# A change to a kernel

A Trainium2 kernel in raw Bass. Each change is traced through the code before it is run; then its result is given, and at the end why.

## The inputs

From the reference program:

~~~python
D_MODEL = 1024
BATCH = 1
SEQ = 128
DEPTH = 2
DEC_BATCH = 1
DEC_SEQ = 256
PAST_LEN = 128
GRID_W = 64
N_RG = (DEPTH + 1) // 2
N_GLA = DEPTH // 2
N_ADA = 6
EPS = 1e-6
D_RNN = D_MODEL
CONV_W = 4
CONV_LEFT = 2
RG_BLOCKS = 16
RG_BW = D_RNN // RG_BLOCKS
RG_C = 8.0
GLA_HEADS = 4
GLA_DK = D_MODEL // 2 // GLA_HEADS
GLA_DV = D_MODEL // GLA_HEADS
GLA_QK = GLA_HEADS * GLA_DK
GLA_V = GLA_HEADS * GLA_DV
GLA_RANK = 16
GLA_TAU = 16.0
GLA_CHUNK = 64
GLA_IN = 2 * GLA_QK + 2 * GLA_V + 2 * GLA_RANK
PEER_HEADS = 8
PEER_NKEYS = 128
PEER_N = PEER_NKEYS * PEER_NKEYS
PEER_DKEY = 256
PEER_HALF = PEER_DKEY // 2
PEER_TOPK = 16
PEER_BLOCK = 128
kernel_name = 'hybrid_rglru_gla_peer_diffusion_step'
~~~

The reference program's inputs, by name, type and shape:

~~~text
x_prompt: float32 [1, 128, 1024]
x_sample: float32 [1, 256, 1024]
state_rglru: float32 [1, 1, 2, 1024]
state_gla: float32 [1, 1, 2, 4, 128, 256]
c: float32 [1, 1024]
c_ctx: float32 [1024]
norm1_g: float32 [2, 1024]
norm2_g: float32 [2, 1024]
ada_w: float32 [2, 1024, 6144]
ada_b: float32 [2, 6144]
peer_wq: float32 [2, 1024, 2048]
peer_k1: float32 [2, 8, 128, 128]
peer_k2: float32 [2, 8, 128, 128]
peer_u: float32 [2, 16384, 1024]
peer_v: float32 [2, 16384, 1024]
rg_w_in: float32 [1, 1024, 2048]
rg_conv_w: float32 [1, 4, 1024]
rg_conv_b: float32 [1, 1024]
rg_wa: float32 [1, 2, 16, 64, 64]
rg_ba: float32 [1, 2, 1024]
rg_wi: float32 [1, 2, 16, 64, 64]
rg_bi: float32 [1, 2, 1024]
rg_lambda: float32 [1, 2, 1024]
rg_w_out: float32 [1, 1024, 1024]
gla_w_in: float32 [1, 1024, 3104]
gla_w_alpha: float32 [1, 2, 16, 512]
gla_b_alpha: float32 [1, 2, 512]
gla_norm_g: float32 [1, 1024]
gla_w_out: float32 [1, 1024, 1024]
final_norm_g: float32 [1024]
~~~

## The kernel

This version passes the check below. Parts that the changes do not touch are left out, as marked.

~~~python
from contextlib import ExitStack
import concourse.bass as bass
from concourse import mybir
P = 128
D = 1024
C = D // P
TP, TS = 128, 256
T = TP + TS
NT = T // P
DEPTH = 2
NMOD = 6
GRID_W = 64
ROWS = TS // GRID_W
EPS_COL = 0
SLABS = 4
SW = 256
PAD_L, PAD_R = 2, 1
WX = T + PAD_L + PAD_R
WPAD = WX + PAD_L + PAD_R
S0 = TP + PAD_L + PAD_R
HEADS, DK, DV = 4, 128, 256
CH = 64
NCH = T // CH
RANK = 16
TAU = 16.0
PH, NK, TOPK = 8, 128, 16
NEXP = NK * NK
NB = NT * PH
US, VS, DS = 8, 12, 8
RG_C = 8.0
GELU_C = 0.7978845608028654
AW = 3120
NEG = -3.0e38
F32 = mybir.dt.float32
U32 = mybir.dt.uint32
ALU = mybir.AluOpType
ACT = mybir.ActivationFunctionType
AX_X = mybir.AxisListType.X
V_COND, V_N1, V_N2, V_ADAB = 0, 16, 32, 48
V_CW, V_CB, V_BA, V_BI, V_LAM, V_H0, V_BAL, V_GNG, V_FG, V_EPS, V_END = (
    144, 176, 184, 200, 216, 232, 248, 256, 264, 272, 273)
SEQ = [("ada", j) for j in range(8)]
_ada = iter(range(8, 48))
for _j in range(4):
    SEQ += [("rg_in", _j)] + [("ada", next(_ada)) for _ in range(4)]
SEQ += [("ada", next(_ada)) for _ in range(8)]
for _j in range(4, 8):
    SEQ += [("rg_in", _j)] + [("ada", next(_ada)) for _ in range(4)]
SEQ += [("rg_out", _j) for _j in range(4)]
PLACE = {item: k for k, item in enumerate(SEQ)}
_more = PLACE["rg_out", 0]
SLOT = [k % (SLABS + 2) if k < _more else 2 + (k - _more) % SLABS for k in range(len(SEQ))]
TURN = [SLOT[:k].count(SLOT[k]) for k in range(len(SEQ))]
BEFORE = [max([i for i in range(k) if SLOT[i] == SLOT[k]], default=None) for k in range(len(SEQ))]
BLOCKS = []
for _l in range(DEPTH):
    BLOCKS += [(_l, _h, _t) for _h in range(PH) for _t in (1, 2)] + [(_l, _h, 0) for _h in range(PH)]
NBLK = len(BLOCKS)
class Stream:
    def __init__(self, tag, w, a, n, rot, rot_end):
        self.tag, self.w, self.a, self.n = tag, w, a, n
        self.nt, self.nch = n // P, n // CH
        self.G = 512 // n
        self.ng = C // self.G
        self.steps = 3 if w else 2
        heads = range(HEADS)
        uses = [("t", i, "V", self.G) for i in range(self.ng)] + [("n", 0, "A", 1), ("z", 0, "V", 1)]
        uses += [("l", i, "A", self.G) for i in range(self.ng)] + [("q", i, "A", 1) for i in range(self.ng)]
        uses += [("v", i, "V", 1) for i in heads] + [("g", i, "A", 1) for i in range(self.ng)]
        uses += [("kt", i, "A", 1) for i in range(2 * self.nt)] + [("at", i, "V", 1) for i in range(self.nt)]
        plan = ["u0", "o0", "u1", "m0", "o1", "u2", "m1", "o2", "u3", "m2", "o3", "m3"]
        for step in plan:
            h = int(step[1])
            if step[0] == "u":
                uses += [("u", (h, i), "V", 1) for i in range(2 * self.steps)]
            else:
                uses += [(step[0], h, "A", 2 if step[0] == "o" else 1)]
        uses += [("w", i, "V", self.G) for i in range(self.ng)] + [("n", 1, "A", 1)]
        uses += [("x", i, "A", 1) for i in range(2 * self.nt)]
        end = [("T", i, "V", self.G) for i in range(self.ng)] + [("n", 2, "A", 1)]
        self.bank, self.k, self.by, self.at, self.back = {}, {}, {}, {}, {}
        count, last = {"A": 0, "V": 0}, {}
        for k, (name, i, eng, incs) in enumerate(uses + end):
            banks = rot if k < len(uses) else rot_end
            b = banks[(k if k < len(uses) else k - len(uses)) % len(banks)]
            key = (name, i)
            self.k[key], self.bank[key], self.by[key], self.at[key] = k, b, eng, count[eng]
            self.back[key] = last.get(b)
            count[eng] += incs
            last[b] = (eng, count[eng])
            if k == len(uses) - 1:
                self.mixed = dict(count)
        self.stages = [("wal", 0), ("acc", 0)] + [("t", i) for i in range(self.ng)] + [("n", 0), ("n1", 0), ("n2", 0), ("z", 0)]
        self.stages += [("l", i) for i in range(self.ng)] + [("q", i) for i in range(self.ng)] + [("ls", 0)]
        self.stages += [("v", i) for i in heads] + [("cs", 0)] + [("g", i) for i in range(self.ng)] + [("e", 0), ("k3", 0)]
        self.stages += [("kt", i) for i in range(2 * self.nt)] + [("at", i) for i in range(self.nt)]
        for step in plan:
            h = int(step[1])
            self.stages += [("u", (h, i)) for i in range(2 * self.steps)] if step[0] == "u" else [(step[0], h)]
        self.stages += [("w", i) for i in range(self.ng)]
        self.stages += [("n", 1), ("n1", 1), ("n2", 1)] + [("x", i) for i in range(2 * self.nt)]
        self.final = [("acc", 1)] + [("T", i) for i in range(self.ng)] + [("n", 2), ("y", 0)]
STREAMS = [Stream("P", 0, 0, TP, (0, 1), (0, 1)), Stream("S", 1, TP, TS, (2, 3, 4, 5, 6, 7), (2, 3, 4, 5))]
PROMPT, SAMPLE = STREAMS
JOINT = 2
ON = {"PE": ("t", "n", "z", "l", "q", "v", "g", "kt", "at", "u", "o", "m", "w", "x", "T"),
      "ACT": ("wal", "acc", "t", "w", "T", "n", "n2", "l", "ls", "q", "e", "g", "kt", "o", "m", "x"),
      "DVE": ("wal", "t", "T", "w", "n1", "z", "cs", "v", "k3", "at", "u", "m", "y")}
SPECIAL = (16, 17, 18, 19, 20, 21, 22, 23, 24, 25, 40, 41)
AT = {
    "PE": {
        2: [256, 256, 256, 256, 260, 267, 268, 268, 268, 268, 268, 268, 268, 268, 268, 268, 268, 268, 268, 268,
            268, 268, 277, 277, 277, 277, 277, 277, 277, 277, 277, 277, 277, 287, 289, 289, 289, 289, 289, 289,
            289, 289, 289, 289, 289, 289, 289, 289, 289, 289, 289, 289, 289, 289, 289, 289, 289, 289, 289, 290,
            294, 294, 294, 294, 297, 304, 304, 304, 304, 640, 640, 640, 640, 644],
        3: [384, 384, 389, 394, 397, 397, 398, 401, 404, 404, 406, 406, 410, 416, 422, 422, 422, 422, 425, 436,
            436, 438, 438, 439, 439, 446, 452, 452, 452, 453, 453, 454, 454, 454, 454, 455, 468, 468, 468, 470,
            471, 485, 491, 499, 504, 504, 768, 768, 768],
        8: [0, 0, 26, 27, 58, 59, 90, 91, 122, 123, 154, 155, 308, 309, 311, 312, 314, 315, 324, 325, 401, 401,
            436, 436, 468, 468, 499, 499, 532, 533, 535, 536, 539, 540, 601, 602, 608, 608, 644, 644, 660, 661,
            676, 677],
    },
    "ACT": {
        2: [1, 289, 289, 290, 299, 300, 302, 305, 307, 307, 307, 307, 307, 312, 312, 312, 312, 312, 312, 312,
            312, 312, 321, 321, 321, 321, 335, 335, 335, 335, 335, 335, 335, 336, 340, 340, 340, 341, 345, 348,
            352, 352, 352, 352, 721, 721, 733, 734, 734, 734],
        3: [352, 433, 433, 446, 447, 449, 451, 451, 458, 461, 461, 469, 478, 478, 484, 484, 502, 518, 518, 520,
            520, 536, 538, 539, 556, 570, 571, 572, 577, 577, 864, 864, 864, 864],
        8: [1, 37, 37, 73, 73, 109, 109, 145, 145, 181, 181, 217, 356, 357, 359, 361, 361, 373, 374, 459, 461,
            499, 500, 535, 536, 569, 571, 607, 608, 609, 611, 613, 613, 685, 685, 685, 685, 733, 734, 751, 752,
            769, 770, 787],
    },
    "DVE": {
        2: [0, 329, 337, 339, 339, 339, 346, 359, 359, 359, 359, 359, 359, 364, 377, 379, 379, 379, 379, 379,
            379, 379, 379, 379, 379, 379, 379, 379, 379, 379, 379, 379, 379, 379, 379, 379, 379, 379, 379, 379,
            379, 379, 379, 384, 387, 390, 397, 399, 809, 820, 820, 820, 821],
        3: [399, 488, 500, 500, 509, 520, 521, 522, 524, 524, 540, 543, 560, 560, 561, 563, 565, 574, 580, 580,
            580, 580, 580, 580, 580, 581, 600, 600, 600, 603, 603, 620, 624, 640, 640, 959, 959, 959],
        9: [40, 80, 120, 160, 200, 240, 280, 319, 399, 417, 760, 760],
    },
}
def pieces(engine, slots):
    todo = {3 - w: [(w, name, i) for name, i in STREAMS[w].stages + STREAMS[w].final if name in ON[engine]] for w in range(2)}
    if engine != "DVE":
        todo[8] = [(w, name, h) for w in (JOINT, 1, 0) for h in range(2 if w == JOINT else 0, PH) for name in ("pq", "ps")]
    else:
        todo[9] = [(None, "tops", g) for g in SPECIAL]
    table = [[] for _ in range(slots)]
    for k in sorted(todo):
        for at, piece in zip(AT[engine][k], todo[k], strict=True):
            table[at].append(piece)
    return table
ACT_SLOTS, DVE_SLOTS = 18, 20
QUERY_AT = {JOINT: 0, 1: PH, 0: 2 * PH}
STAGES = {"PE": pieces("PE", NBLK * TOPK + 1), "ACT": pieces("ACT", ACT_SLOTS * NBLK + 1),
          "DVE": pieces("DVE", DVE_SLOTS * NBLK + 1)}
class Chain:
    def __init__(self, eng, sem):
        self.eng, self.sem, self.n = eng, sem, 0
    def mark(self, ins):
        self.n += 1
        ins.then_inc(self.sem, 1)
        return self.n
    def need(self, n):
        self.eng.wait_ge(self.sem, n)
    def __call__(self, ins):
        self.need(self.mark(ins))
def build(nc, x_t, pos_t, vecs, ident_d, mask_d, iota_d, keys_t, ada_w, peer_wq, peer_u, peer_v, rg_w_in,
          rg_wa, rg_wi, rg_w_out, gla_w_in, w_alpha, state_gla, gla_w_out, y_t, st_rg, st_gla):
    ctx = ExitStack()
    with ctx:
        def sb(name, shape, dt=F32):
            return ctx.enter_context(nc.sbuf_tensor(name, shape, dt))
        sems = {}
        def sem(name):
            if name not in sems:
                sems[name] = ctx.enter_context(nc.semaphore(name))
            return sems[name]
        xT = sb("xT", [P, C, T])
        big = sb("big", [P, 44224])
        vec = sb("vec", [P, V_END])
        ident = sb("ident", [P, P])
        ones = sb("ones", [P, P])
        zrow = sb("zrow", [1, P])
        iota16 = sb("iota16", [P, TOPK])
        cond = sb("cond", [P, C, 2])
        mods_of = [sb(f"mods{i}", [P, NMOD * C, 2]) for i in range(DEPTH)]
        gs_of = [sb(f"gs{i}", [P, 2, C, 2]) for i in range(DEPTH)]
        sd = sb("sd", [P, T])
        rstd = sb("rstd", [P, T])
        lamv = sb("lamv", [P, 5, 2 * C])
        dec4 = sb("dec4", [P, 2 * C])
        ndec8 = sb("ndec8", [P, 2 * C])
        rgfin = sb("rgfin", [P, 2, C])
        wz = sb("wz", [P, C, 2 * RANK])
        small = sb("small", [P, 2 * T + 2 * HEADS * NCH])
        def part(at, size):
            return big[:, at:at + size]
        def chunks(a):
            return a.rearrange("p (c t) -> p c t", c=C)
        slab = [part(31936 + i * C * SW, C * SW).rearrange("p (c n) -> p c n", c=C) for i in range(SLABS + 2)]
        hT, gate_br = chunks(part(0, C * T)), chunks(part(3072, C * T))
        xpad = chunks(part(6144, C * WPAD))
        xr = chunks(part(9264, C * WX))
        g_a = [chunks(part(12360, C * WX)), chunks(part(21648, C * WX))]
        g_i = [chunks(part(15456, C * WX)), chunks(part(24744, C * WX))]
        g_b = [chunks(part(18552, C * WX)), chunks(part(6144, C * WX))]
        sq, xn = chunks(part(21648, C * T)), chunks(part(18552, C * T))
        bd_flat = part(27840, 4 * C * P)
        bd = bd_flat.rearrange("p (k c m) -> p k c m", k=4, c=C)
        pos_buf = part(3072, C * TS)
        ada_rows = small[:, 0:512]
        mask = small[:, 256:768].bitcast(U32)
        ubuf = [part(i * D, D) for i in range(US)]
        vbuf = [part((US + i) * D, D) for i in range(VS)]
        glab = slab[4:6]
        B = [part(21504 + 2048 * i, 2048) for i in range(9)]
        Q = [B[2][:, 0:D], B[2][:, D:2 * D], B[6][:, 0:D], B[6][:, D:2 * D], B[7][:, 0:D], B[7][:, D:2 * D], B[8][:, 0:D],
             B[8][:, D:2 * D], part(20480, D)]
        xtok0 = part(20480, 3 * D)
        hP0 = chunks(part(25088, C * T))
        PROMPT.xtok = [xtok0[:, 0:D], Q[3]]
        SAMPLE.xtok = [xtok0[:, D:3 * D], B[3]]
        PROMPT.hP, SAMPLE.hP = chunks(Q[2]), chunks(B[0])
        pkeys = [part(28160, 2048), B[4]]
        wq = {JOINT: part(30208, 2048), 1: B[5], 0: B[5]}
        qT = {JOINT: [part(32256 + T * i, T) for i in range(2)], 1: [B[1][:, i * TS:(i + 1) * TS] for i in range(2)],
              0: [Q[6][:, i * TP:(i + 1) * TP] for i in range(2)]}
        def score_slots(a, nt):
            return [[a[:, (2 * s + half) * nt * NK:(2 * s + half + 1) * nt * NK].rearrange("p (t k) -> p t k", t=nt)
                     for half in range(2)] for s in range(2)]
        scores_at = {JOINT: score_slots(part(23552, 1536), NT), 1: score_slots(B[1][:, 512:1536], 2),
                     0: score_slots(Q[6][:, 256:768], 1)}
        def mixer_memory(s, arrays, attm, s0):
            n = s.n
            s.sq, s.xn, s.hT, s.vtok, s.silu, s.qk, s.la, s.labs, s.bc, s.qin, s.kin = arrays
            s.sq, s.xn, s.hT, s.silu, s.oT = (chunks(a) for a in (s.sq, s.xn, s.hT, s.silu, s.bc))
            s.vtok = s.vtok.rearrange("p (t v) -> p t v", t=s.nt)
            s.kst, s.kst_tok = s.labs, s.qk.rearrange("p (d t f) -> p d t f", d=2, t=s.nt)
            s.state = [a[:, 0:2 * s.steps * DV].rearrange("p (d n v) -> p d n v", d=2, n=s.steps)
                       for a in (s.la, s.kin)]
# ... lines 242 to 277 left out
        def kept(g):
            layer, h, t = BLOCKS[g]
            return 4 + h if t == 0 else g % 4
        psum = ctx.enter_context(nc.psum_tensor("psum", [P, 8 * 512], F32))
# ... lines 282 to 292 left out
        SEG = [(0, TP), (TP, T)]
        LOADS = []
        for todo in STAGES["PE"]:
            for w, name, i in todo:
                if name in ("q", "g", "w"):
                    per = STREAMS[w].G // 2
                    base = {"q": 0, "g": 8, "w": 12}[name]
                    LOADS += [(w, name, i, base + i * per + j) for j in range(per)]
                elif name == "v":
                    LOADS += [(w, name, i, 4 + i)]
                elif name == "pq":
                    LOADS += [(w, name, i, None)]
        GLAB = [(w, name, i, m) for w, name, i, m in LOADS if m is not None]
        GLAB_AT = {(w, m): k for k, (w, name, i, m) in enumerate(GLAB)}
        block = ctx.enter_context(nc.Block())
        @block.sync
        def _(sp):
            def wait_used(k):
                name, j = SEQ[k]
                if name == "ada":
                    sp.wait_ge(sem("ada_used"), j + 1)
                else:
                    sp.wait_ge(sem(name + "_mm"), 2 * j + 2)
            sources = {"rg_in": rg_w_in[0], "rg_out": rg_w_out[0]}
            def stream(first, end):
                for k in range(first, end):
                    name, j = SEQ[k]
                    w = ada_w[j // 24] if name == "ada" else sources[name]
                    n = j % 24 if name == "ada" else (j + 4) % 8 if name == "rg_in" else j
                    if BEFORE[k] is not None:
                        wait_used(BEFORE[k])
                    sp.dma_start(slab[SLOT[k]][:, :, :],
                                 w.rearrange("(c p) n -> p c n", p=P)[:, :, n * SW:(n + 1) * SW]
                                 ).then_inc(slab_in[SLOT[k]], 16)
            def queries(w, h):
                src = peer_wq[0 if w == JOINT else 1].rearrange("(c p) n -> p c n", p=P)
                sp.dma_start(wq[w].rearrange("p (c n) -> p c n", c=C), src[:, :, h * SW:(h + 1) * SW]).then_inc(wq_in, 16)
            def mixer_slab(k):
                w, name, i, m = GLAB[k]
                src, n = (gla_w_out[0], m - 12) if m >= 12 else (gla_w_in[0, :, 0:3 * D], m)
                if k >= 2:
                    uw, uname, ui, um = GLAB[k - 2]
                    sp.wait_ge(sem(STREAMS[uw].tag + "mm"), STREAMS[uw].k[uname, ui] + 1)
                sp.dma_start(glab[k % 2], src.rearrange("(c p) n -> p c n", p=P)[:, :, n * SW:(n + 1) * SW]
                             ).then_inc(glab_in[k % 2], 16)
# ... lines 338 to 341 left out
            sp.wait_ge(sem("ada_used"), 48)
            queries(JOINT, 0)
            sp.wait_ge(sem("q_mm"), 2)
            queries(JOINT, 1)
            sp.wait_ge(sem("rg_fin"), 1)
            sp.dma_start(st_rg, rgfin[:, :, :]).then_inc(sem("st_rg_out"), 16)
# ... lines 348 to 370 left out
        def _(pool):
# ... lines 372 to 377 left out
            for g, (layer, h, t) in enumerate(BLOCKS):
                if t == 0:
                    pool.wait_ge(sem("idx_p"), PH * layer + h + 1)
                else:
                    pool.wait_ge(sem("idx_s"), 2 * PH * layer + 2 * h + t)
                rows = idx[kept(g)]
                for j in range(TOPK):
# ... lines 385 to 398 left out
        def _(act):
# ... lines 400 to 419 left out
            def rows(group):
                act.wait_ge(sem("ada_used"), 8 * (group + 1))
                if group:
                    act.wait_ge(sem("ada_cols"), group)
                act.activation(ada_rows, bank[5 + group % 3], ACT.Copy).then_inc(sem("ada_rows"), 1)
            def squares(n):
                for c in range(C):
                    act.wait_ge(sem("x_ev"), C * n + c + 1)
                    act.activation(sq[:, c, :], xT[:, c, :], ACT.Square).then_inc(sem("sq_ready"), 1)
            def deviation(n):
                act.wait_ge(sem("ss_ready"), n + 1)
                act.activation(sd[:, :], bank[4][:, 0:T], ACT.Sqrt, scale=1.0 / D,
                               bias=vec[:, V_EPS:V_EPS + 1]).then_inc(sem("sd_ready"), 1)
            def modulate(n):
                act.wait_ge(sem("gs_ready"), n + 1)
                for c in range(C):
                    if c % 2 == 0:
                        act.wait_ge(sem("xn_ready"), 4 * n + c // 2 + 1)
                    for s, (a, b) in enumerate(SEG):
                        act.activation((hP0 if n else hT)[:, c, a:b], xn[:, c, a:b], ACT.Identity,
                                       scale=gs_of[0][:, n, c, s:s + 1], bias=mods_of[0][:, 3 * n * C + c, s:s + 1]
                                       ).then_inc(sem("h_ready"), 1)
            def queries(w, h):
                width = T if w == JOINT else STREAMS[w].n
                if w == 0 and h == 0:
                    act.wait_ge(sem("st_gla_out0"), 64)
                for half in range(2):
                    act.wait_ge(sem("q_mm"), 2 * (QUERY_AT[w] + h) + half + 1)
                    act.activation(qT[w][half], bank[6 + half][:, 0:width], ACT.Copy).then_inc(sem("q_ev"), 1)
            def scores(w, h):
                nt = NT if w == JOINT else STREAMS[w].nt
                if h >= 2:
                    if w == JOINT:
                        act.wait_ge(sem("idx_s"), 2 * (h - 1))
                        act.wait_ge(sem("idx_p"), h - 1)
                    elif w == 1:
                        act.wait_ge(sem("idx_s"), 2 * PH + 2 * (h - 1))
                    else:
                        act.wait_ge(sem("idx_p"), PH + h - 1)
                for half in range(2):
                    act.wait_ge(sem("s_mm"), 2 * (QUERY_AT[w] + h) + half + 1)
# ... lines 461 to 463 left out
            def mixer(w, name, i):
                s = STREAMS[w]
                mm, ea, ed = sem(s.tag + "mm"), sem(s.tag + "ea"), sem(s.tag + "ed")
                n = s.n
                out = bank[s.bank[name, i]] if (name, i) in s.bank else None
                def square(dst, first, at):
                    for j in range(s.G):
                        c = first * s.G + j
                        act.wait_ge(ed, at + j + 1)
                        act.activation(dst[:, c, :], xT[:, c, s.a:s.a + n], ACT.Square).then_inc(sem(s.tag + "sq"), 1)
                if name == "wal":
# ... lines 475 to 486 left out
                elif name == "t":
                    square(s.sq, i, s.at["t", i])
                elif name == "w":
                    square(s.sq2, i, s.at["w", i])
                elif name == "T":
                    square(s.sq3, i, s.at["T", i])
                elif name == "n":
                    act.wait_ge(mm, s.k["n", i] + 1)
# ... lines 495 to 512 left out
                elif name == "ls":
                    act.wait_ge(ea, s.at["l", s.ng - 1] + s.G)
                    link(act.activation(s.labs, s.la, ACT.Abs))
                    link(act.activation(s.labs, s.labs, ACT.Exp, scale=-1.0))
# ... lines 517 to 543 left out
                elif name == "o":
# ... lines 545 to 550 left out
                    if w == 0:
                        act.wait_ge(ed, s.at["u", (i, 3)] + 1)
                        for d in range(2):
                            act.dma_start(st_gla[d, i], s.state[i % 2][:, d, 1, :]).then_inc(sem(f"st_gla_out{i % 2}"), 16)
# ... lines 555 to 560 left out
                elif name == "x":
                    act.wait_ge(mm, s.k["x", i] + 1)
                    act.activation(s.xtok[1][:, i * 512:(i + 1) * 512], out, ACT.Copy).then_inc(ea, 1)
            def stages(slot):
                for w, name, i in STAGES["ACT"][slot]:
                    if name == "pq":
                        queries(w, i)
                    elif name == "ps":
                        scores(w, i)
                    else:
                        mixer(w, name, i)
            def rows_of(g):
                r, slot = kept(g), ACT_SLOTS * g
                layer, h, t = BLOCKS[g]
                if t == 0:
                    act.wait_ge(sem("idx_p"), PH * layer + h + 1)
                else:
                    act.wait_ge(sem("idx_s"), 2 * PH * layer + 2 * h + t)
                act.activation(sc[r][:, :], sc[r][:, :], ACT.Exp, bias=nmax[r][:, 0:1], accum_out=esum[r][:, 0:1]
                               ).then_inc(sem("exp_ready"), 1)
                stages(slot + 1)
                act.wait_ge(sem("inner_ready"), g + 1)
                act.activation(tanh[g % 2][:, :], inner[g % 2][:, :], ACT.Tanh, scale=GELU_C
                               ).then_inc(sem("tanh_ready"), 1)
                stages(slot + 2)
                act.wait_ge(sem("w_ready"), g + 1)
                for j in range(TOPK):
# ... lines 588 to 590 left out
                    act.activation(diag[n % DS][:, :], ident[:, :], ACT.Copy, scale=wts[g % 3][:, j:j + 1]
                                   ).then_inc(sem("diag_ready"), 1)
                    stages(slot + 3 + j)
            squares(0)
            deviation(0)
# ... lines 596 to 636 left out
            modulate(1)
            queries(JOINT, 0)
            for g in range(6):
                act.wait_ge(sem("xt_mm"), g + 1)
                act.activation(xtok0[:, g * 512:(g + 1) * 512], bank[4 + g % 2], ACT.Copy).then_inc(sem("xt_ev"), 1)
            scores(JOINT, 0)
            queries(JOINT, 1)
            scores(JOINT, 1)
            stages(0)
            for g in range(NBLK):
                rows_of(g)
        @block.tensor
        def _(pe):
            def wait_slab(k):
                pe.wait_ge(slab_in[SLOT[k]], 16 * (TURN[k] + 1))
            ada_at = 0
            def ada_slabs(n):
                nonlocal ada_at
                for four in range(ada_at, ada_at + n, 4):
                    group = four // 8
                    out = bank[5 + group % 3]
                    if four % 8 == 0:
                        if group >= 3:
                            pe.wait_ge(sem("ada_rows"), group - 2)
                        pe.matmul(out, zrow[0:1, :], zrow[0:1, 0:1].to_broadcast([1, 512]), start=True, stop=True,
                                  skip_group_check=True)
                    o = four // SLABS % 2 * SW
                    for c in range(C):
                        for a in range(four, four + 4):
# ... lines 666 to 668 left out
                            mm = pe.matmul(out[32 * s:32 * s + 2, o:o + SW], cond[:, c, :], slab[SLOT[k]][:, c, :],
                                           start=False, stop=(c == C - 1), skip_group_check=True)
                            if c == C - 1:
                                mm.then_inc(sem("ada_used"), 1)
                ada_at += n
            def ada_columns(group):
                pe.wait_ge(sem("ada_rows"), group + 1)
                if group == 0:
                    pe.wait_ge(const_in, 32)
                    pe.wait_ge(sem("sd_ready"), 1)
                else:
                    pe.wait_ge(sem("ada_mod"), group)
                for i in range(4):
                    mm = pe.transpose(bank[4][:, i * P:(i + 1) * P], ada_rows[:, i * P:(i + 1) * P], ident[:, :])
                mm.then_inc(sem("ada_cols"), 1)
            def square_sum(n, c):
                pe.wait_ge(sem("sq_ready"), C * n + c + 1)
                if n == 1 and c == 0:
                    pe.wait_ge(sem("ada_mod"), 6)
                mm = pe.matmul(bank[4][:, 0:T], ones[:, :], sq[:, c, :], start=(c == 0), stop=(c == C - 1))
                if c == C - 1:
                    mm.then_inc(sem("ss_ready"), 1)
            def project(name, n, out, rhs, signal, ready=None, chunks=range(C)):
                k = PLACE[name, n // 2]
                if n % 2 == 0 and chunks[0] == 0:
                    wait_slab(k)
                for c in chunks:
                    if ready is not None:
                        pe.wait_ge(ready[0], ready[1][c])
                    mm = pe.matmul(out, slab[SLOT[k]][:, c, (n % 2) * P:(n % 2 + 1) * P], rhs[:, c, :],
                                   start=(c == 0), stop=(c == C - 1))
                if chunks[-1] == C - 1:
                    mm.then_inc(signal, 1)
            def queries(w, h):
                width = T if w == JOINT else STREAMS[w].n
                k = QUERY_AT[w] + h
                pe.wait_ge(wq_in, 16 * (k + 1))
                if k >= 1:
                    pe.wait_ge(sem("s_ev"), 2 * k)
                if w != JOINT and h == 0:
                    pe.wait_ge(sem(STREAMS[w].tag + "h"), 2 * C)
                    pe.wait_ge(sem("Sea"), SAMPLE.mixed["A"])
                    pe.wait_ge(sem("Sed"), SAMPLE.mixed["V"])
                rhs = hP0 if w == JOINT else STREAMS[w].hP
                weights = wq[w].rearrange("p (c n) -> p c n", c=C)
                for half in range(2):
# ... lines 715 to 720 left out
            def scores(w, h):
                k = QUERY_AT[w] + h
                pe.wait_ge(keys_in, 16 if w == JOINT else 32)
                table = pkeys[0 if w == JOINT else 1]
                for half in range(2):
                    pe.wait_ge(sem("q_ev"), 2 * k + half + 1)
                    o = (2 * h + half) * NK
                    for t in range(NT if w == JOINT else STREAMS[w].nt):
                        mm = pe.matmul(bank[6 + half][:, t * P:(t + 1) * P], qT[w][half][:, t * P:(t + 1) * P],
                                       table[:, o:o + NK], start=True, stop=True)
                    mm.then_inc(sem("s_mm"), 1)
            def zero_acc(w):
                for b in acc_banks[w]:
                    pe.matmul(bank[b], zrow[0:1, :], zrow[0:1, 0:1].to_broadcast([1, 512]), start=True, stop=True,
                              skip_group_check=True)
            def mixer(w, name, i):
                s = STREAMS[w]
                mm_sem, ea, ed = sem(s.tag + "mm"), sem(s.tag + "ea"), sem(s.tag + "ed")
                n, G = s.n, s.G
# ... lines 740 to 743 left out
                def slab_of(m):
                    k = GLAB_AT[s.w, m]
                    pe.wait_ge(glab_in[k % 2], 16 * (k // 2 + 1))
                    return glab[k % 2]
                def project(base, rhs):
                    for j in range(G):
                        if j % 2 == 0:
                            weights = slab_of(base + i * G // 2 + j // 2)
                        for c in range(C):
                            mm = pe.matmul(out[:, j * n:(j + 1) * n], weights[:, c, j % 2 * P:(j % 2 + 1) * P],
                                           rhs[:, c, :], start=(c == 0), stop=(c == C - 1), skip_group_check=True)
                    return mm
                if name in ("t", "T"):
# ... lines 757 to 773 left out
                elif name == "l":
                    pe.wait_ge(ed, s.at["z", 0] + 1)
                    pe.wait_ge(sem(s.tag + "wal_in"), 32)
                    for j in range(G):
                        c = i * G + j
                        mm = pe.matmul(out[:, j * n:(j + 1) * n], s.wal[:, c // 4, (c % 4) * DK:(c % 4 + 1) * DK], s.zT,
                                       start=True, stop=True, skip_group_check=True)
                elif name == "q":
                    mm = project(0, s.hT)
# ... lines 783 to 787 left out
                elif name == "v":
                    weights = slab_of(4 + i)
                    for t in range(s.nt):
                        for c in range(C):
                            mm = pe.matmul(out[:, t * DV:(t + 1) * DV], s.hT[:, c, t * P:(t + 1) * P], weights[:, c, :],
                                           start=(c == 0), stop=(c == C - 1), skip_group_check=True)
                elif name == "kt":
                    pe.wait_ge(sem(s.tag + "k3"), 2)
                    d, t = i // s.nt, i % s.nt
                    for h in range(HEADS):
                        o = d * HEADS * n + h * n + t * P
                        mm = pe.transpose(out[:, h * P:(h + 1) * P], s.kst[:, o:o + P], ident[:, :])
                elif name == "at":
                    pe.wait_ge(sem(s.tag + "k3"), 6)
                    for odd in range(2):
                        for d in range(2):
                            for h in range(HEADS):
                                o = d * HEADS * n + h * n + i * P + odd * CH
                                mm = pe.matmul(out[odd * CH:(odd + 1) * CH, (4 * d + h) * CH:(4 * d + h + 1) * CH],
                                               s.kin[:, o:o + CH], s.qin[:, o:o + CH], start=True, stop=True,
                                               skip_group_check=True)
                elif name == "u":
                    h, k = i
# ... lines 811 to 813 left out
                    if (h, k) == (0, 0):
                        pe.wait_ge(ea, s.at["kt", 2 * s.nt - 1] + 1)
                    mm = pe.matmul(out[:, 0:DV], s.kst_tok[r:r + CH, d, chunk // 2, h * P:(h + 1) * P],
                                   s.vtok[r:r + CH, chunk // 2, h * DV:(h + 1) * DV], start=True, stop=True)
                elif name == "o":
                    pe.wait_ge(ed, s.at["u", (i, 2 * s.steps - 1)] + 1)
                    pe.wait_ge(sem(s.tag + "att"), s.nt)
                    if s.s0 is not None:
                        pe.wait_ge(s0_in, 16)
                    st = s.state[i % 2]
                    for v2 in range(2):
                        vs = slice(v2 * P, (v2 + 1) * P)
                        for t in range(s.nt):
                            terms = [(t * P, P, s.vtok[:, t, i * DV + v2 * P:i * DV + (v2 + 1) * P], s.att2[:, t, i, :])]
                            for chunk in (2 * t, 2 * t + 1):
                                for d in range(2):
                                    o = d * HEADS * n + i * n + chunk * CH
                                    step = chunk - 1 if d == 0 else s.nch - 2 - chunk
                                    if step >= 0:
                                        terms.append((chunk * CH, CH, st[:, d, step, vs], s.qin[:, o:o + CH]))
                                    elif s.s0 is not None:
                                        terms.append((chunk * CH, CH, s.s0[:, d, i, vs], s.qin[:, o:o + CH]))
                            for k, (o, width, left, right) in enumerate(terms):
                                mm = pe.matmul(out[:, v2 * n + o:v2 * n + o + width], left, right, start=(k == 0),
                                               stop=(k == len(terms) - 1), skip_group_check=True)
                elif name == "m":
                    pe.wait_ge(ea, s.at["o", i] + 1)
                    for v2 in range(2):
                        mm = pe.matmul(out[:, 0:n], ones[:, :], s.osq[:, v2, :], start=(v2 == 0), stop=(v2 == 1))
# ... lines 843 to 848 left out
                mm.then_inc(mm_sem, 1)
            def stages(slot):
                for w, name, i in STAGES["PE"][slot]:
                    if name == "pq":
                        queries(w, i)
                    elif name == "ps":
                        scores(w, i)
                    else:
                        mixer(w, name, i)
            def rows_of(g):
                t = BLOCKS[g][2]
                for j in range(TOPK):
                    n = g * TOPK + j
                    pe.wait_ge(v_in[n % VS], 16 * (n // VS + 1))
                    pe.wait_ge(sem("diag_ready"), n + 1)
                    for half in range(2):
                        mm = pe.matmul(acc[t][:, half * 512:(half + 1) * 512], diag[n % DS][:, :],
                                       vbuf[n % VS][:, half * 512:(half + 1) * 512], start=False, stop=True,
                                       skip_group_check=True)
                    mm.then_inc(v_free, 1)
                    stages(n + 1)
            pe.wait_ge(sem("ones_set"), 2)
            pe.wait_ge(sem("cond_ready"), 1)
# ... lines 872 to 884 left out
            for n in range(4 * C):
# ... lines 886 to 890 left out
                else:
                    pe.wait_ge(sem("rg_in_ev"), n + 5)
                pe.matmul(bank[n % 4][:, 0:WX], bd[:, n // C, c, :], xr[:, c, :], start=True, stop=True
                          ).then_inc(sem("rg_gate_mm"), 1)
                if n % 16 == 15:
# ... lines 896 to 920 left out
            for c in range(3, C):
                square_sum(1, c)
            queries(JOINT, 0)
            for g in range(6):
                if g == 0:
# ... lines 926 to 931 left out
                mm.then_inc(sem("xt_mm"), 1)
            scores(JOINT, 0)
            queries(JOINT, 1)
            scores(JOINT, 1)
            pe.wait_ge(sem("xt_ev"), 6)
            zero_acc(1)
            zero_acc(0)
            stages(0)
            for g in range(NBLK):
                if g == 24:
# ... lines 942 to 950 left out
        def _(dve):
# ... lines 952 to 992 left out
            def norm(n):
                dve.wait_ge(sem("sd_ready"), n + 1)
                link(dve.reciprocal(rstd[:, :], sd[:, :]))
                for c in range(0, C, 2):
                    dve.tensor_tensor(xn[:, c:c + 2, :], xT[:, c:c + 2, :],
                                      rstd[:, :].unsqueeze(1).to_broadcast([P, 2, T]), ALU.mult
                                      ).then_inc(sem("xn_ready"), 1)
            def top16(two):
                marks = [link.mark(dve.max(v[:, 0:8], vals)) for vals, room, v, i in two]
                for m, (vals, room, v, i) in zip(marks, two):
                    link.need(m)
                    dve.max_index(i[:, 0:8], v[:, 0:8], vals)
                marks = [link.mark(dve.match_replace(room, v[:, 0:8], vals, NEG)) for vals, room, v, i in two]
                second = []
                for m, (vals, room, v, i) in zip(marks, two):
                    link.need(m)
                    second.append(link.mark(dve.max(v[:, 8:16], room)))
                for m, (vals, room, v, i) in zip(second, two):
                    link.need(m)
                    last = link.mark(dve.max_index(i[:, 8:16], v[:, 8:16], room))
                return last
            def row_tops(g):
                layer, h, t = BLOCKS[g]
                w = JOINT if layer == 0 else 1 if t else 0
                dve.wait_ge(sem("s_ev"), 2 * (QUERY_AT[w] + h + 1))
                table = scores_at[w][h % 2]
                k = t - 1 if w == 1 else t
                link.need(top16([(table[half][:, k, :], work[:, half * NK:(half + 1) * NK], v12[:, half, :],
                                  i12u[:, half, :]) for half in range(2)]))
            def choose(g):
# ... lines 1023 to 1051 left out
            def mixer(w, name, i):
                s = STREAMS[w]
                mm, ea, ed = sem(s.tag + "mm"), sem(s.tag + "ea"), sem(s.tag + "ed")
                n, half = s.n, HEADS * s.n
                out = bank[s.bank[name, i]] if (name, i) in s.bank else None
                halves = [slice(0, half), slice(half, 2 * half)]
                def residual(first, layer, row, permuted=False):
                    for j in range(s.G):
                        c = first * s.G + j
                        x, y = xT[:, c, s.a:s.a + n], out[:, j * n:(j + 1) * n]
                        if permuted:
                            x = x.rearrange("p (r w) -> p r w", r=ROWS)
                            y = y.rearrange("p (w r) -> p r w", r=ROWS)
                        dve.scalar_tensor_tensor(x, y, mods_of[layer][:, row * C + c, w:w + 1], x, ALU.mult, ALU.add
                                                 ).then_inc(ed, 1)
# ... lines 1067 to 1076 left out
                elif name == "n1":
                    dve.wait_ge(ea, s.at["n", i] + 1)
                    link(dve.reciprocal(s.rstd, s.sd))
                    dst = s.xn2 if i else s.xn
# ... lines 1081 to 1084 left out
                elif name == "y":
                    dve.wait_ge(ea, s.at["n", 2] + 1)
                    link(dve.reciprocal(s.rstd, s.sd))
                    for c in range(C):
# ... lines 1089 to 1117 left out
                elif name == "k3":
                    dve.wait_ge(ea, s.at["q", s.ng - 1] + 1)
                    dve.wait_ge(sem(s.tag + "e"), 3)
                    qv, kv = s.qk[:, halves[0]], s.qk[:, halves[1]]
                    for dst, src, other in ((s.kst, s.kst, kv), (s.kin, s.kin, kv), (s.qin, s.la, qv)):
                        for d in range(2):
                            dve.tensor_tensor(dst[:, halves[d]], src[:, halves[d]], other, ALU.mult
                                              ).then_inc(sem(s.tag + "k3"), 1)
                elif name == "at":
                    dve.wait_ge(mm, s.k["at", i] + 1)
                    if i == 0:
                        dve.wait_ge(mask_in, 16)
                        link(dve.memset(s.att2, 0.0))
                    link(dve.memset(s.attm, 0.0))
                    dve.copy_predicated(s.attm, mask, out).then_inc(ed, 1)
                    dve.wait_ge(ed, s.at["at", i] + 1)
                    for r in (0, CH):
                        link(dve.tensor_tensor(s.att2[r:r + CH, i, :, r:r + CH],
# ... lines 1136 to 1138 left out
                elif name == "u":
# ... lines 1140 to 1154 left out
                    else:
# ... lines 1156 to 1158 left out
                        else:
                            dve.wait_ge(ed, s.at["u", (h, k - 1)] + 1)
                            prev = st[:, d, step - 1, :]
                        o = d * HEADS * s.nch + h * s.nch + chunk
                        dve.scalar_tensor_tensor(st[:, d, step, :], prev, s.gdec[:, o:o + 1], u, ALU.mult, ALU.add
                                                 ).then_inc(ed, 1)
                elif name == "m":
                    dve.wait_ge(ea, s.at["m", i] + 1)
                    link(dve.reciprocal(s.rstd, s.sd))
                    dve.memset(flag[:, :], 0.0).then_inc(sem(s.tag + "or"), 1)
                    marks = []
                    for v2 in range(2):
                        c = 2 * i + v2
                        marks.append(link.mark(dve.scalar_tensor_tensor(
                            s.oT[:, c, :], s.oT[:, c, :], vec[:, V_GNG + c:V_GNG + c + 1], s.rstd, ALU.mult, ALU.mult)))
                    link.need(marks[1])
# ... lines 1175 to 1177 left out
                    ins.then_inc(sem(s.tag + "og"), 1)
            def stages(slot):
                for w, name, i in STAGES["DVE"][slot]:
                    if name == "tops":
                        row_tops(i)
                        choose(i)
                    else:
                        mixer(w, name, i)
            def rows_of(g):
                layer, h, t = BLOCKS[g]
                slot = DVE_SLOTS * g
                x = (PROMPT if t == 0 else SAMPLE).xtok[layer]
                if t == 2:
# ... lines 1191 to 1194 left out
                for j in range(TOPK):
                    n = g * TOPK + j
                    dve.wait_ge(u_in[n % US], 16 * (n // US + 1))
                    dve.scalar_tensor_tensor(ubuf[n % US], ubuf[n % US], 1.0, x, ALU.mult, ALU.mult,
                                             accum_out=dot[:, j:j + 1]).then_inc(u_free, 1)
                    stages(slot + 1 + j)
                ahead = g + 2
                look = ahead < NBLK and ahead not in SPECIAL
                dve.wait_ge(u_free, (g + 1) * TOPK)
                link(dve.tensor_tensor(inn[:, :], dot[:, :], dot[:, :], ALU.mult))
                link(dve.tensor_scalar(inn[:, :], inn[:, :], 0.044715, 1.0, ALU.mult, ALU.add))
                dve.tensor_tensor(inn[:, :], inn[:, :], dot[:, :], ALU.mult).then_inc(sem("inner_ready"), 1)
                stages(slot + 17)
                if look:
                    row_tops(ahead)
                stages(slot + 18)
                dve.wait_ge(sem("exp_ready"), g + 1)
                link(dve.reciprocal(rz[:, :], esum[r][:, :]))
# ... lines 1213 to 1217 left out
                dve.scalar_tensor_tensor(wts[g % 3][:, :], tanh[g % 2][:, :], 1.0, sc[r][:, :], ALU.add, ALU.mult
                                         ).then_inc(sem("w_ready"), 1)
                stages(slot + 19)
                if look:
                    choose(ahead)
                stages(slot + 20)
            def peers():
                for g in range(2):
                    row_tops(g)
                    choose(g)
                dve.wait_ge(sem("xt_ev"), 6)
                stages(0)
                for g in range(NBLK):
                    rows_of(g)
# ... lines 1232 to 1286 left out
def kernel(**inputs):
# ... lines 1288 to 1292 left out
    def feat(v):
        v = v.reshape(-1, C, P)
        return v.transpose(2, 0, 1).reshape(P, -1)
# ... lines 1296 to 1302 left out
    def to_feat(x):
        return np.ascontiguousarray(x.T.reshape(C, P, -1).transpose(1, 0, 2))
# ... lines 1305 to 1321 left out
    keys = np.stack([a["peer_k1"], a["peer_k2"]], axis=2)
    keys = np.ascontiguousarray(keys.transpose(4, 0, 1, 2, 3).reshape(P, DEPTH, 2 * PH * NK))
    j, i = np.arange(P)[:, None] % CH, np.arange(CH)[None, :]
    mask = np.concatenate([np.tile(j <= i, (1, HEADS)), np.tile(j >= i, (1, HEADS))], axis=1).astype(np.uint32)
    arrays = {
        "x_t": to_feat(x), "pos_t": to_feat(pos), "vecs": vecs, "ident": np.eye(P, dtype=f), "mask": mask,
        "iota": np.tile(np.arange(TOPK, dtype=f), (P, 1)), "keys_t": keys,
# ... lines 1329 to 1335 left out
    ins = [nc.dram_tensor("in_" + k, v.shape, mb.dt.from_np(v.dtype), kind="ExternalInput").ap() for k, v in arrays.items()]
    outs = [nc.dram_tensor("out_" + k, s, mb.dt.float32, kind="ExternalOutput").ap() for k, s in (
# ... lines 1338 to 1346 left out
~~~

## The check

Each version is built for the chip and then run in the instruction-level simulator with its race detector on. The run must end, and the outputs must be finite and agree with the reference within bounds. A version can fail by a data race, a semaphore race, a deadlock, NaN or inf, wrong values, a read of memory that it has not written, or a refusal by the build. The simulator fills memory that was never written with NaN and refuses most reads of bytes that still belong to an earlier tile.

## Change 1, to the kernel above

~~~diff
--- before.py
+++ after.py
@@ -109,34 +109,34 @@
 SPECIAL = (16, 17, 18, 19, 20, 21, 22, 23, 24, 25, 40, 41)
 AT = {
     "PE": {
-        2: [256, 256, 256, 256, 260, 267, 268, 268, 268, 268, 268, 268, 268, 268, 268, 268, 268, 268, 268, 268,
-            268, 268, 277, 277, 277, 277, 277, 277, 277, 277, 277, 277, 277, 287, 289, 289, 289, 289, 289, 289,
-            289, 289, 289, 289, 289, 289, 289, 289, 289, 289, 289, 289, 289, 289, 289, 289, 289, 289, 289, 290,
-            294, 294, 294, 294, 297, 304, 304, 304, 304, 640, 640, 640, 640, 644],
-        3: [384, 384, 389, 394, 397, 397, 398, 401, 404, 404, 406, 406, 410, 416, 422, 422, 422, 422, 425, 436,
-            436, 438, 438, 439, 439, 446, 452, 452, 452, 453, 453, 454, 454, 454, 454, 455, 468, 468, 468, 470,
-            471, 485, 491, 499, 504, 504, 768, 768, 768],
-        8: [0, 0, 26, 27, 58, 59, 90, 91, 122, 123, 154, 155, 308, 309, 311, 312, 314, 315, 324, 325, 401, 401,
-            436, 436, 468, 468, 499, 499, 532, 533, 535, 536, 539, 540, 601, 602, 608, 608, 644, 644, 660, 661,
-            676, 677],
+        2: [256, 256, 256, 256, 272, 272, 288, 288, 288, 288, 288, 288, 304, 304, 304, 304, 320, 320, 320, 336,
+            336, 336, 352, 352, 352, 352, 352, 352, 352, 352, 352, 352, 352, 352, 368, 368, 368, 368, 368, 368,
+            368, 368, 384, 384, 384, 384, 384, 384, 384, 384, 384, 384, 384, 384, 384, 384, 384, 384, 384, 384,
+            384, 384, 384, 384, 384, 384, 384, 384, 384, 640, 640, 640, 640, 656],
+        3: [384, 384, 384, 384, 384, 384, 384, 400, 400, 416, 416, 432, 432, 448, 464, 464, 464, 464, 464, 480,
+            480, 496, 496, 496, 496, 512, 512, 512, 512, 512, 528, 528, 528, 544, 544, 544, 544, 560, 560, 560,
+            560, 576, 592, 592, 608, 608, 768, 768, 768],
+        8: [0, 0, 32, 32, 64, 64, 96, 96, 128, 128, 160, 160, 384, 384, 384, 384, 384, 384, 384, 384, 416, 416,
+            448, 448, 480, 480, 512, 512, 608, 608, 624, 624, 624, 624, 640, 640, 640, 656, 656, 656, 672, 672,
+            688, 688],
     },
     "ACT": {
-        2: [1, 289, 289, 290, 299, 300, 302, 305, 307, 307, 307, 307, 307, 312, 312, 312, 312, 312, 312, 312,
-            312, 312, 321, 321, 321, 321, 335, 335, 335, 335, 335, 335, 335, 336, 340, 340, 340, 341, 345, 348,
-            352, 352, 352, 352, 721, 721, 733, 734, 734, 734],
-        3: [352, 433, 433, 446, 447, 449, 451, 451, 458, 461, 461, 469, 478, 478, 484, 484, 502, 518, 518, 520,
-            520, 536, 538, 539, 556, 570, 571, 572, 577, 577, 864, 864, 864, 864],
-        8: [1, 37, 37, 73, 73, 109, 109, 145, 145, 181, 181, 217, 356, 357, 359, 361, 361, 373, 374, 459, 461,
-            499, 500, 535, 536, 569, 571, 607, 608, 609, 611, 613, 613, 685, 685, 685, 685, 733, 734, 751, 752,
-            769, 770, 787],
+        2: [1, 289, 289, 290, 299, 300, 307, 307, 325, 325, 325, 325, 326, 334, 343, 343, 343, 370, 379, 379,
+            388, 389, 397, 397, 397, 397, 415, 416, 432, 432, 432, 432, 432, 432, 432, 432, 432, 432, 432, 432,
+            432, 432, 432, 432, 721, 721, 732, 733, 734, 739],
+        3: [432, 432, 432, 432, 432, 432, 433, 433, 442, 452, 452, 487, 506, 506, 523, 523, 559, 577, 578, 595,
+            613, 631, 631, 631, 662, 667, 667, 680, 685, 685, 864, 864, 864, 864],
+        8: [1, 37, 37, 73, 73, 109, 109, 145, 145, 181, 181, 217, 432, 432, 432, 432, 433, 433, 433, 460, 469,
+            499, 505, 535, 541, 571, 577, 607, 685, 685, 703, 703, 704, 704, 721, 721, 730, 739, 739, 751, 757,
+            769, 775, 787],
     },
     "DVE": {
-        2: [0, 329, 337, 339, 339, 339, 346, 359, 359, 359, 359, 359, 359, 364, 377, 379, 379, 379, 379, 379,
-            379, 379, 379, 379, 379, 379, 379, 379, 379, 379, 379, 379, 379, 379, 379, 379, 379, 379, 379, 379,
-            379, 379, 379, 384, 387, 390, 397, 399, 809, 820, 820, 820, 821],
-        3: [399, 488, 500, 500, 509, 520, 521, 522, 524, 524, 540, 543, 560, 560, 561, 563, 565, 574, 580, 580,
-            580, 580, 580, 580, 580, 581, 600, 600, 600, 603, 603, 620, 624, 640, 640, 959, 959, 959],
-        9: [40, 80, 120, 160, 200, 240, 280, 319, 399, 417, 760, 760],
+        2: [0, 329, 337, 339, 339, 351, 359, 397, 399, 413, 419, 419, 439, 451, 457, 459, 459, 459, 459, 459,
+            459, 475, 477, 479, 479, 479, 479, 479, 479, 479, 479, 479, 479, 479, 479, 479, 479, 479, 479, 479,
+            479, 479, 479, 479, 479, 479, 479, 479, 814, 820, 820, 820, 831],
+        3: [479, 479, 479, 479, 494, 520, 540, 540, 547, 549, 580, 592, 600, 600, 620, 620, 629, 640, 640, 654,
+            660, 660, 660, 667, 680, 680, 691, 700, 700, 709, 720, 720, 740, 753, 760, 959, 959, 959],
+        9: [40, 80, 120, 160, 200, 240, 280, 319, 479, 479, 777, 793],
     },
 }
 def pieces(engine, slots):
~~~

### Trace

1. The diff changes only the `AT` table; no buffer, bank, semaphore, shape or instruction is altered.
   - PE lists 2 and 3: slots of the sample mixer and of the prompt mixer. List 8: slots of the `pq`/`ps` query and score pieces.
   - ACT lists 2, 3 and 8: the same pieces on the activation engine (slots of 18 per block).
   - DVE lists 2 and 3: mixer pieces on the vector engine (slots of 20 per block). List 9: the `tops` pieces of the `SPECIAL` blocks.
   What moves is where each engine issues pieces relative to its peer rows, so banks, overlaid buffers and blocking waits are all touched through order.

2. Geometry. `STREAMS[0]` is the prompt: n=128, G=512//128=4, ng=2, steps=2. `STREAMS[1]` is the sample: n=256, G=2, ng=4, steps=3. `todo = {3 - w: ...}` gives list 2 to the sample and list 3 to the prompt.
   `for k in sorted(todo)` appends pieces to a slot in key order, so within one slot the order is list 2, then list 3, then list 8 (or 9 on DVE). Every engine runs its slot serially, and a `wait_ge` blocks all that follows.

3. PE list 2, mapped by hand. Sample pieces number 74 (69 stages plus T0..T3 and `n` 2).
   - 256: t0..t3. 272: n, z. 288: l0..l3, q0, q1. 304: q2, q3, v0, v1. 320: v2, v3, g0. 336: g1..g3.
   - 352: four kt, two at, six u of head 0 (12). 368: o0, six u of head 1, m0 (8).
   - 384: o1 through m3 (18), w0..w3, n1, x0..x3, 27 in all. 640: T0..T3. 656: n2.
   Question: does the sample mixer still own banks 2 to 7 when the layer-1 sample peers start? Block 24 starts at row 384, and `stages(n + 1)` for n=383 is slot 384, issued before `if g == 24`. PE order is kept. The waits at g == 24 are left out, so nothing more is claimed there.

4. PE list 3, first entries. Prompt pieces in `ON["PE"]` order: t0, t1, n, z, l0, l1, q0, q1, v0 and so on. The list opens with 384 seven times, so t0, t1, n, z, l0, l1 and q0 all sit in slot 384. In the old list l0 was at 397.

5. PE list 8. The JOINT heads 2 to 7 take the first twelve entries, 0,0 to 160,160. The next entry is `("pq")` for w=1, h=0, then `("ps")` for w=1, h=0. Both are now 384; in the old table they were 308 and 309. Eight entries are 384, so heads 0 to 3 of the sample queries all lie in slot 384. By step 2 they come after the sample's 27 pieces and after the prompt's t0..q0.

6. DVE lists. Prompt DVE pieces in order: wal, t0, t1, n1, z, cs, v0... The new list 3 begins 479, 479, 479, 479, 494, so wal, t0, t1 and n1 are at 479 and z is at 494.
   List 9 pairs `SPECIAL` with slots: block 16 at 40, block 23 at 319, blocks 24 and 25 at 479, block 40 at 777, block 41 at 793.
   Slot 479 = 20·23+19, which is `stages(slot + 19)` of block 23. Slot 494 = 20·24+14, which is `stages(slot + 1 + j)` of block 24 at j=13. So DVE issues `row_tops(24)` before the prompt's z.

7. Question: can PE pass the prompt's l0 in slot 384? Its lines are `elif name == "l":` and `pe.wait_ge(ed, s.at["z", 0] + 1)`. The counter `at` for DVE uses: t0 takes 4 and t1 takes 4, so `at["z", 0]` = 8 and the wait is for `Ped` ≥ 9.
   The eight increments of t0 and t1 come from `residual`, at DVE slot 479. The printed `n1` lines mark the link and do not raise `ed`. The ninth belongs to z, `("z", 0, "V", 1)`, at DVE slot 494. The body of DVE z is left out, but the use plan assigns it that one increment and no earlier DVE piece of the prompt has another use in the plan. Hence l0 needs DVE to reach slot 494.

8. Question: can DVE reach slot 494? Before it comes `tops` for block 24 in slot 479. `BLOCKS[24]` is (1, 0, 1), so w=1 and h=0, and `row_tops` runs `dve.wait_ge(sem("s_ev"), 2 * (QUERY_AT[w] + h + 1))` = 2·(8+0+1) = 18.
   The eight JOINT heads account for 16. Increments 17 and 18 come from ACT's `scores(1, 0)`, which first runs `act.wait_ge(sem("s_mm"), 2 * (QUERY_AT[w] + h) + half + 1)`, that is `s_mm` ≥ 17 and 18.

9. Who raises `s_mm` to 17? PE `scores(1, 0)` by `mm.then_inc(sem("s_mm"), 1)`, the `ps` piece in PE slot 384. That piece stands behind the prompt's l0 in the same slot (steps 2, 4, 5). The ring is closed: PE l0 waits for DVE z; DVE z stands behind `row_tops(24)`; `row_tops(24)` waits for ACT `scores(1, 0)`; that waits for PE `ps(1, 0)`, behind l0.

10. Could anything release the ring? PE executes MATMULs in program order by the Trainium skill's TensorE page, which lets only LDWEIGHTS be pulled ahead of matmuls; a later `ps` cannot overtake the blocked l0, and a sequencer wait comes before it. The vector engine's queue is strict FIFO by the same page. Semaphore `s_ev` has no other printed source above 16, and `Ped` reaches 9 only through z.
   In the old table the ring was open: `ps(1, 0)` sat at 309, before the prompt's l0 at 397, so `row_tops(24)` at 399 could finish and z at 509 followed.

11. Remaining places. ACT puts prompt wal, acc, t0, t1, n, n2 at 432 and `pq`/`ps` of w=1, h=0 also at 432, after them; PE n and z at slot 384 and DVE n1 at 479 come ahead of the blocked pieces, so these waits do not form an earlier ring among themselves. On DVE the prompt's t0, t1 and n1 precede `tops` in slot 479 and are fed by PE t0, t1 and n, which precede l0. The late entries (640, 768 on PE; 814 to 831 and 959 on DVE) are never reached. Parts of `mixer`, `queries` and `scores` are left out; they hold no printed line that issues another z or another `ps`.

12. Weighing. No instruction, space or operand is added. Buffer and bank order under the shifted schedule gives no race printed before row 384, while the ring of steps 7 to 9 is met on every schedule because it rests on program order of PE, DVE and ACT. The forecast is a hang after row 383: PE stuck at the prompt's first `l`, DVE at `row_tops(24)`, ACT waiting for `q_mm` or `s_mm` of the sample's first layer-1 head.

Verdict before the run: it deadlocks (chance of passing: 4 in 100).

### Result

The version deadlocked.

~~~text
DeadlockException: Deadlock detected!
simulate(): machine quiescent with 29 timeline(s) still parked — deadlock:
  core 0 I-12374: parked on SemWait { wait: SyncWait { sync_type: semaphore, id: 206, ant_name: Some("Ped"), wait_mode: sem_ge_imm, wait_value: Some(9), wait_reg: None }, receive_overhead_ns: 12 }
  core 0 I-17543: parked on SemWait { wait: SyncWait { sync_type: semaphore, id: 184, ant_name: Some("s_ev"), wait_mode: sem_ge_imm, wait_value: Some(18), wait_reg: None }, receive_overhead_ns: 7 }
  core 0 I-228: parked on SemWait { wait: SyncWait { sync_type: semaphore, id: 143, ant_name: Some("q_mm"), wait_mode: sem_ge_imm, wait_value: Some(18), wait_reg: None }, receive_overhead_ns: 0 }
[cut]
~~~

## Trying a fix

Steps 7 to 9 found this ring: the `Ped` wait for 9 is PE's prompt `l0` in slot 384, and the `s_ev` wait for 18 is `row_tops(24)` in DVE slot 479, ahead of `z` at 494. The `q_mm` 18 line is likely a query-load wait; the rest is cut.

~~~diff
--- before.py
+++ after.py
@@ -114,5 +114,5 @@
             368, 368, 384, 384, 384, 384, 384, 384, 384, 384, 384, 384, 384, 384, 384, 384, 384, 384, 384, 384,
             384, 384, 384, 384, 384, 384, 384, 384, 384, 640, 640, 640, 640, 656],
-        3: [384, 384, 384, 384, 384, 384, 384, 400, 400, 416, 416, 432, 432, 448, 464, 464, 464, 464, 464, 480,
+        3: [384, 384, 384, 384, 385, 385, 385, 400, 400, 416, 416, 432, 432, 448, 464, 464, 464, 464, 464, 480,
             480, 496, 496, 496, 496, 512, 512, 512, 512, 512, 528, 528, 528, 544, 544, 544, 544, 560, 560, 560,
             560, 576, 592, 592, 608, 608, 768, 768, 768],
@@ -125,5 +125,5 @@
             388, 389, 397, 397, 397, 397, 415, 416, 432, 432, 432, 432, 432, 432, 432, 432, 432, 432, 432, 432,
             432, 432, 432, 432, 721, 721, 732, 733, 734, 739],
-        3: [432, 432, 432, 432, 432, 432, 433, 433, 442, 452, 452, 487, 506, 506, 523, 523, 559, 577, 578, 595,
+        3: [432, 432, 432, 432, 432, 432, 435, 435, 442, 452, 452, 487, 506, 506, 523, 523, 559, 577, 578, 595,
             613, 631, 631, 631, 662, 667, 667, 680, 685, 685, 864, 864, 864, 864],
         8: [1, 37, 37, 73, 73, 109, 109, 145, 145, 181, 181, 217, 432, 432, 432, 432, 433, 433, 433, 460, 469,
~~~

PE now issues the sample queries of heads 0 to 3 in slot 384 before `l0`, `l1` and `q0` in 385. Row 384 needs its `diag`, so ACT may evacuate `l0` and `l1` only after it; slot 435 is the first such place, and 433 would close a second ring. `z` at 494 precedes that row's `w_ready`. The load order also changes, with the prompt's `q0` slabs after four query loads; left-out waits there are the main risk. Chance of passing: 82 in 100.

The patched version deadlocked.

~~~text
DeadlockException: Deadlock detected!
simulate(): machine quiescent with 13 timeline(s) still parked — deadlock:
  Core 0: PE waits for ACT, ACT waits for PE.
  Core 0: PE is stuck at I-13334 (Matmult, kernel.py:816): Pea (Sem205) is 18 and must be >= 20. ACT I-8310 (Activation, kernel.py:548) would add 1, but comes 5 instructions after I-8303, where ACT is stuck; 12 more instructions would add to it.
  Core 0: ACT is stuck at I-8303 (Activation, kernel.py:448): q_mm (Sem143) is 30 and must be >= 31. PE I-13344 (Matmult, kernel.py:718) would add 1, but comes 9 instructions after I-13334, where PE is stuck; 17 more instructions would add to it.
[cut]
~~~

### A second try, on top of the first

The first ring is gone; another that it hid now shows. The prompt's `at["o", 1]` is 18 and `o` adds 2, so `Pea` 20 means `o1` evacuated. The piece with that bank wait is `u` (2, 1), two uses later on the prompt's two banks. ACT has `o1` at 578, behind `pq` (1, 7) at 577, which waits for `q_mm` 2·(8+7)+1 = 31. PE raises that in slot 512, where list 3, `u` (2, 1) included, precedes list 8. ACT's `pq` must follow its `o1`, so it moves to 578. A like slip is likely at ACT 631: `m3` overwrites `sd`, so its left-out body likely waits for `Por` from DVE `m2` at 720, after `w_ready` of block 35. That needs `tanh` of block 35, which ACT issues after slot 631. Slot 632 follows it.

~~~diff
--- before.py
+++ after.py
@@ -126,7 +126,7 @@
             432, 432, 432, 432, 721, 721, 732, 733, 734, 739],
         3: [432, 432, 432, 432, 432, 432, 435, 435, 442, 452, 452, 487, 506, 506, 523, 523, 559, 577, 578, 595,
-            613, 631, 631, 631, 662, 667, 667, 680, 685, 685, 864, 864, 864, 864],
+            613, 631, 631, 632, 662, 667, 667, 680, 685, 685, 864, 864, 864, 864],
         8: [1, 37, 37, 73, 73, 109, 109, 145, 145, 181, 181, 217, 432, 432, 432, 432, 433, 433, 433, 460, 469,
-            499, 505, 535, 541, 571, 577, 607, 685, 685, 703, 703, 704, 704, 721, 721, 730, 739, 739, 751, 757,
+            499, 505, 535, 541, 571, 578, 607, 685, 685, 703, 703, 704, 704, 721, 721, 730, 739, 739, 751, 757,
             769, 775, 787],
     },
~~~

Slot 578 lies behind block 32's `inner_ready`, which DVE reaches after its `u` (1, 3) at 654 and without PE's later slots. ACT then runs `o1`, PE passes `u` (2, 1) and issues the last sample query, and ACT's `pq` finishes before it waits for `w_ready`. In slot 632 `m3` still precedes everything that needs it. No signal, count or buffer changes. A third ring resting on a left-out wait in the prompt's tail is the main risk. Chance of passing: 77 in 100.

The patched version passed the check.

The run confirms that the two `AT` repairs together open both rings; the patched version was not run on a chip. They cure the fault by reordering pieces. Given up: `l0`, `l1` and `q0` sharing PE slot 384, so the layer-1 sample `pq` and `ps` pieces of heads 0 to 3 now come before them on PE. The bank wait of `u` (2, 1) stands in left-out lines; the second message supports it, with PE stuck at the `u` matmul for `Pea` 20. The move of `m3` to 632 rests on a guess at left-out lines and was not tested alone, so it is unproven and may be more order than needed.

## Why change 1 failed

Each engine runs its slots in order and a `wait_ge` stops everything behind it; `pieces` appends list 3 before list 8, so within a slot the prompt's mixer goes before the sample's queries. Before change 1 the first sample `pq` and `ps` had PE slots of their own, ahead of the prompt's first `l`.

The second ring follows the same rule on two engines. When PE and ACT share two pieces that each hand work from PE to ACT, both engines need them in an order that lets each wait be met. PE may not reuse the bank of `o1` for `u` (2, 1) until ACT has evacuated `o1`, so ACT's `o1` may not stand behind a `pq` whose matmuls PE issues after that `u`. Before the change ACT had `o1` in slot 518 and that `pq` in 571, and PE had the `u` in 453 and the `pq` in 499.

Both rings are real program order, so a chip would hang too (not run).

The trace in hindsight. The forecast was right, and by the real cause of the first hang. It named no second fault, and the first try's run showed one: the prompt's `u` (2, 1) and the sample's last `pq` in PE slot 512, against ACT slots 577 and 578. Step 11 looked for other rings only among the pieces around slot 384 and set the late entries aside as never reached; it did not pair the slots between them.

One detail is false, and neither ring rests on it: step 6 lists DVE's `cs` before `v0`, but `self.stages` puts `v` of all four heads before `cs`. The chain in steps 8 and 9 skips a link: ACT stands in `queries(1, 0)` at `q_mm` ≥ 17 before it reaches `scores`, so step 12's "`q_mm` or `s_mm`" resolves to `q_mm` by the code. Step 7 rested on the left-out body of DVE's `z`, and steps 8 to 10 on the left-out `s_ev` increment in `scores`; the parked values support both, and so does the patched version's pass.

To carry over. When a table that places pieces in per-engine program order is changed, take each blocking wait and check that its producer does not sit, through another engine's queue, behind the waiter. Include the order inside one shared slot and the waits for a reused bank, and go on past the first ring to the later slots.
